# A change to a kernel

A Trainium2 kernel in raw Bass for eight cores. Each change is traced through the code before it is run; then its result is given, and at the end why.

## The inputs

From the reference program:

~~~python
D_MODEL = 1024
BATCH = 4
SEQ = 8192
DEPTH = 1
CHUNK = 64
MIX_WIDTH = D_MODEL
CONV_WIDTH = MIX_WIDTH // 2
CONV_GROUPS = 8
CONV_K = 3
GMLP_WIDTH = MIX_WIDTH - CONV_WIDTH
GMLP_HEADS = 8
GMLP_HEAD_DIM = GMLP_WIDTH // GMLP_HEADS
GMLP_BLOCK = 128
D_FF = 4 * D_MODEL
IN_PROJ = 3 * CONV_WIDTH + 2 * GMLP_WIDTH
EPS = 1e-6
kernel_name = "hybrid_conv_gmlp_parallel_block"
def setup_inputs(seed: int = 0) -> dict:
    key = jax.random.key(seed)
    ks = jax.random.split(key, 16)
    f32 = jnp.float32
    nrm = lambda k, shape, scale: (jax.random.normal(k, shape, f32) * scale)
    return {
        "x": jax.random.normal(ks[0], (BATCH, SEQ, D_MODEL), f32),
        "norm1_g": 1.0 + nrm(ks[1], (DEPTH, D_MODEL), 0.02),
        "w_in": nrm(ks[2], (DEPTH, D_MODEL, IN_PROJ), D_MODEL ** -0.5),
        "conv_w": nrm(ks[3], (DEPTH, CONV_WIDTH, CONV_K), CONV_K ** -0.5),
        "gmlp_ln_g": 1.0 + nrm(ks[4], (DEPTH, GMLP_WIDTH), 0.02),
        "gmlp_ln_b": nrm(ks[5], (DEPTH, GMLP_WIDTH), 0.02),
        "gmlp_ws": nrm(ks[6], (DEPTH, GMLP_HEADS, GMLP_BLOCK, GMLP_BLOCK), GMLP_BLOCK ** -0.5),
        "gmlp_bs": 1.0 + nrm(ks[7], (DEPTH, GMLP_HEADS, GMLP_BLOCK), 0.02),
        "out_norm_conv_g": 1.0 + nrm(ks[8], (DEPTH, CONV_WIDTH), 0.02),
        "out_norm_gmlp_g": 1.0 + nrm(ks[9], (DEPTH, GMLP_WIDTH), 0.02),
        "w_out": nrm(ks[10], (DEPTH, MIX_WIDTH, D_MODEL), MIX_WIDTH ** -0.5),
        "norm2_g": 1.0 + nrm(ks[11], (DEPTH, D_MODEL), 0.02),
        "w_up": nrm(ks[12], (DEPTH, D_MODEL, D_FF), D_MODEL ** -0.5),
        "w_down": nrm(ks[13], (DEPTH, D_FF, D_MODEL), D_FF ** -0.5),
        "final_g": 1.0 + nrm(ks[14], (D_MODEL,), 0.02),
    }
~~~

## The kernel

This version passes the check below. Parts that the changes do not touch are left out, as marked.

~~~python
import contextlib
import itertools
import numpy as np
import concourse.bass as bass
import concourse.mybir as mybir
from concourse.bass_utils import run_bass_kernel_spmd
F32 = mybir.dt.float32
BF16 = mybir.dt.bfloat16
ALU = mybir.AluOpType
AF = mybir.ActivationFunctionType
NCORES = 8
D = 1024
SEQ = 8192
BATCH = 4
TOK = SEQ * BATCH // NCORES
MT = 512
NMT = TOK // MT
NGRP = NMT // 2
EPS = 1e-6
NPRM = 52
HW = 32
HM = MT // 2
SB = 7
G1, G2, GF, GCONV, GGM, GLN, BLN, CW = 0, 8, 16, 24, 28, 32, 36, 40
class Queue:
    def __init__(self, e):
        self.e = e
        self.had = {}
    def wait_ge(self, sem, value):
        if value > self.had.get(id(sem), 0):
            self.e.wait_ge(sem, value)
            self.had[id(sem)] = value
def step(work, n=1):
    for _ in itertools.islice(work, n):
        pass
def sum_counts():
    order = [("ya", 0), ("yb", 0), ("n2", 0), ("n2", 1), ("n1", 2), ("fn", 0)]
    for g in range(1, NGRP):
        a, b = 2 * g, 2 * g + 1
        order += [("n1", b), ("ya", a), ("yb", a), ("ya", b), ("yb", b), ("n2", a), ("n2", b), ("fn", a - 1)]
        if g < NGRP - 1:
            order.append(("n1", a + 2))
        order.append(("fn", a))
    out, sq, ad = {}, 0, 0
    for i, key in enumerate(order):
        n = 4 if key[0][0] == "y" else 8
        out[key] = (i, sq, ad, n)
        sq, ad = sq + n, ad + n - 1
    return out
def root_counts():
    order = []
    for g in range(NGRP):
        a, b = 2 * g, 2 * g + 1
        order += [("ya", a), ("yb", a), ("ya", b), ("yb", b)]
        if g > 0:
            order.append(("fn", a - 1))
        order.append(("fn", a))
    order += [("t", 0), ("t", 1)]
    return {key: i for i, key in enumerate(order)}
def build_program():
    nc = bass.Bass("TRN2", target_bir_lowering=False)
    xT = nc.dram_tensor("xT", [NMT, 128, 8 * MT], F32, kind="ExternalInput").ap()
    xh = nc.dram_tensor("xh", [128, 8, HW], F32, kind="ExternalInput").ap()
    prm_d = nc.dram_tensor("prm", [128, NPRM], F32, kind="ExternalInput").ap()
    bsf_d = nc.dram_tensor("bsf", [128, 4, 128], F32, kind="ExternalInput").ap()
    wst_d = nc.dram_tensor("wst", [128, 8, 128], F32, kind="ExternalInput").ap()
    wv = nc.dram_tensor("wv", [128, 8, 512], F32, kind="ExternalInput").ap()
    w_in = nc.dram_tensor("w_in", [D, 2560], F32, kind="ExternalInput").ap()
    w_out = nc.dram_tensor("w_out", [D, D], F32, kind="ExternalInput").ap()
    w_up = nc.dram_tensor("w_up", [D, 4096], F32, kind="ExternalInput").ap()
    w_down = nc.dram_tensor("w_down", [4096, D], F32, kind="ExternalInput").ap()
    oT = nc.dram_tensor("oT", [NMT, 128, 8 * MT], F32, kind="ExternalOutput").ap()
    def cut(w):
        return w.rearrange("(k p) n -> p k n", p=128)
# ... lines 75 to 79 left out
    NPIECE = len(pieces)
    SUMS = sum_counts()
    ROOTS = root_counts()
    U = {}
    es = contextlib.ExitStack()
    with es:
        def sb(name, shape, dt):
            return es.enter_context(nc.sbuf_tensor(name, shape, dt))
        def sem(name):
            return es.enter_context(nc.semaphore(name))
        X = [sb(f"X{i}", [128, 8, MT], F32) for i in range(3)]
        HT = sb("HT", [128, 2, 8, MT], BF16)
        SQF = [sb(f"SQF{i}", [128, MT], F32) for i in range(2)]
        SACC = [sb(f"SACC{i}", [128, MT], F32) for i in range(2)]
        SSUM = [sb(f"SSUM{i}", [128, MT], BF16) for i in range(2)]
        RS = [sb(f"RS{i}", [128, MT], F32) for i in range(2)]
        RSF = [sb(f"RSF{i}", [128, MT], F32) for i in range(2)]
        R2 = [sb(f"R2{i}", [128, MT], F32) for i in range(2)]
        MS = [sb(f"MS{i}", [128, MT], F32) for i in range(2)]
        Z = [sb(f"Z{i}", [128, MT + 2], F32) for i in range(2)]
        ZT = sb("ZT", [128, 4, 2], F32)
        YA = sb("YA", [128, 4, MT], F32)
        YB = sb("YB", [128, 4, MT], F32)
        VH = sb("VH", [128, 4, MT], BF16)
        ATY = sb("ATY", [128, 16, MT], BF16)
        RL = [sb(f"RL{i}", [128, MT], F32) for i in range(4)]
        RING = [sb(f"RING{i}", [128, 8, 1024], BF16) for i in range(4)]
        PRM = sb("PRM", [128, NPRM], F32)
        BIAS = sb("BIAS", [128, 4, 128], F32)
        WST = sb("WST", [128, 8, 128], BF16)
        ONESD = sb("ONESD", [128, 128], BF16)
        ONESE = sb("ONESE", [128, 128], BF16)
        ONE1 = sb("ONE1", [128, 64], BF16)
        EPST = sb("EPST", [128, 1], F32)
        LNE = sb("LNE", [128, 2, 4], F32)
        LNS = sb("LNS", [128, 3, 4], F32)
        LNM = sb("LNM", [128, 4, 2], F32)
        BNS = sb("BNS", [128, 4, 6], F32)
        LNR = sb("LNR", [128, 4], F32)
        LNB = sb("LNB", [128, 4], F32)
        PS = [es.enter_context(nc.psum_tensor(f"PS{i}", [128, MT], F32)) for i in range(8)]
        XH = YB[:, 0, 0:8 * HW].rearrange("p (k j) -> p k j", k=8)
        RSH = YB[:, 1, 0:HW]
        CH = YB[:, 2, 0:4 * HW].rearrange("p (c j) -> p c j", c=4)
        ZH = YB[:, 3, 0:4 * HW].rearrange("p (c j) -> p c j", c=4)
        SQH = ATY[:, 0, 0:8 * HW].rearrange("p (k j) -> p k j", k=8)
        HH = ATY[:, 1, 0:8 * HW].rearrange("p (k j) -> p k j", k=8)
        WSF = [RSF[i][:, :].rearrange("p (h i) -> p h i", h=4) for i in range(2)]
        VS = VH[:].rearrange("p t (u j) -> p (t u) j", u=2)
# ... lines 129 to 139 left out
        s_wvl = [sem(f"wv_landed{j}") for j in range(4)]
        s_wv = sem("wv_cast")
        s_w = [sem(f"w_landed{i}") for i in range(NPIECE)]
        s_wvp = sem("wv_piece_landed")
        s_wq = {(i, q): sem(f"wq_landed{i}_{q}") for i in (0, 1, 2, 4) for q in range(4 if i in (1, 4) else 2)}
        s_hta = [sem(f"ht_by_act{h}") for h in range(2)]
        s_htd = sem("ht_by_dve")
        s_pq = sem("squares_for_pe")
        s_sp = sem("pe_square_read")
        s_sq = sem("squares")
        s_ad = sem("square_adds")
        s_ss = sem("ssum_copied")
        s_r2 = sem("r2_done")
        s_lns = sem("v_sums")
        s_lnm = sem("v_variance")
        s_lnr = sem("v_rstd")
        s_lnb = sem("v_bias")
        s_vh = sem("v_normed")
        s_hh = sem("halo_normed")
# ... lines 159 to 173 left out
        def pcol(base, k):
            return PRM[:, base + k:base + k + 1]
        def ybuf(m, which):
            if m < 2 and which == "b":
                return X[2][:, 4 * m:4 * m + 4, :]
            return YA if (m == 0 or (m > 1 and which == "a")) else YB
        def vhat(m):
            return VH if m % 2 == 0 else ATY[:, 12:16, :]
# ... lines 182 to 191 left out
        def x_value(m):
            return 16 * (m // 3 + 1)
        def yn_value(m, which, c):
            return 8 * (m // 2) + (4 if which == "b" else 0) + c + 1
        def at_value(m, p, fc):
            return 32 * (m // 2) + 8 * p + fc + 1
        def root_unused(q, i):
            for (k, m), j in ROOTS.items():
                if j == i - 2 and k == "fn":
                    q.wait_ge(s_fn, 8 * m + 8)
                elif j == i - 2 and k[0] == "y":
                    q.wait_ge(s_yn[m % 2], yn_value(m, k[1], 3))
        def group_of(i, g):
            return 16 * g if i in (0, 1, 2) else 16 * (g + 1)
        block = es.enter_context(nc.Block())
        @block.tensor
        def _(e):
            q = Queue(e)
            taken = [0] * 8
            turn = [0]
            def take(key, b=None):
                if b is None:
                    b = turn[0]
                    turn[0] = (b + 1) % 7
                n = taken[b]
                taken[b] += 1
                U[key] = (b, n + 1)
                if n:
                    q.wait_ge(free[b], n)
                return PS[b], full[b]
# ... lines 222 to 231 left out
            def wait_w(i, g, qs):
                if i in (0, 1, 2) and g == 0 or i == 4 and g > 0:
                    for j in qs:
                        q.wait_ge(s_wq[i, j], 16 * (g if i == 4 else 1))
                else:
                    q.wait_ge(s_w[i], group_of(i, g))
            def project(ps, done, w, rhs, ks, kn=8):
                for k in ks:
                    ins = e.matmul(ps, lhsT=w(k), rhs=rhs(k), start=k == 0, stop=k == kn - 1)
                if ks[-1] == kn - 1:
                    ins.then_inc(done, 1)
            def stat(key, m):
                i, _sq, ad, n = SUMS[key, m]
                ps, done = take((key, m), SB)
                q.wait_ge(s_ad, ad + n - 1)
                ones = ONESE if n == 4 else ONESD
                e.matmul(ps[:, :], lhsT=ones[:, :], rhs=SSUM[i % 2][:, :], start=True, stop=True).then_inc(done, 1)
            def stat_le(m):
                if m < 2:
                    q.wait_ge(s_ss, m + 1)
                    src = SSUM[m]
                else:
                    src = SSUM[SUMS["n1", m][0] % 2]
                ps, done = take(("le", m), SB)
                for t in range(4):
                    ins = e.matmul(ps[:, HW * t:HW * (t + 1)], lhsT=src[:, 128 * t:128 * (t + 1)],
                                   rhs=ONESD[:, 0:HW], start=True, stop=True)
                ins.then_inc(done, 1)
            def first_stat(m, c, ps):
                q.wait_ge(s_pq, 8 * m + c + 1)
                ins = e.matmul(ps[0][:, :], lhsT=ONESD[:, :], rhs=ATY[:, 2 + c, :], start=c == 0, stop=c == 7)
                if c < 7:
                    ins.then_inc(s_sp, 1)
                else:
                    ins.then_inc(ps[1], 1)
            def warm(n, b):
                for _ in range(n):
                    e.matmul(PS[b][:, 0:128], lhsT=ONESD[:, :], rhs=ONESD[:, :], start=True, stop=True)
            def v_tile(m, ts, between=None):
                g, hm = m // 2, m % 2
                for t in ts:
                    if between:
                        between(t)
                    ps, done = take(("v", m, t))
                    for k in range(8):
                        wait_ht(m, False, k)
                        if t == 0 and k == 0 and g > 0:
                            q.wait_ge(s_wvp, 16 * g)
                        ins = e.matmul(ps[:, :], lhsT=HT[:, hm, k, t * 128:(t + 1) * 128], rhs=RING[0][:, k, 512:1024],
                                       start=k == 0, stop=k == 7)
                    ins.then_inc(done, 1)
            def conv_part(m, c, which):
                g, hm = m // 2, m % 2
                slot, off, qq = {"C": (1, 512, 2 + c // 2), "X": (0, 0, c // 2), "B": (1, 0, c // 2)}[which]
                ps, done = take((which, m, c))
                wait_w(slot, g, (qq,))
                wait_ht(m, False, 7)
                project(ps[:, :], done, lambda k: RING[slot][:, k, off + c * 128:off + (c + 1) * 128],
                        lambda k: HT[:, hm, k, :], range(8))
# ... lines 291 to 302 left out
            def conv_pair(m, cs):
                for which in "XC":
                    for c in cs:
                        conv_part(m, c, which)
                if m == 0:
                    halo_z(cs[0] // 2)
                for c in cs:
                    conv_part(m, c, "B")
            def su(m, c):
                g, hm = m // 2, m % 2
                vh = vhat(m)
                ps, done = take(("S", m, c))
                q.wait_ge(s_vh, 4 * m + 4)
                q.wait_ge(s_wsr, 1)
                for t in range(4):
                    for hh in range(2):
                        h = 2 * c + hh
                        ins = e.matmul(ps[64 * hh:64 * hh + 64, t * 128:(t + 1) * 128], lhsT=vh[:, t, h * 64:(h + 1) * 64],
                                       rhs=WST[:, h, :], start=True, stop=True)
                ins.then_inc(done, 1)
                ps, done = take(("U", m, c))
                wait_w(2, g, (c // 2,))
                project(ps[:, :], done, lambda k: RING[2][:, k, c * 128:(c + 1) * 128], lambda k: HT[:, hm, k, :], range(8))
            def y_stat_pe(m, which):
                ps, done = take(("y" + which, m), SB)
                for c in range(4):
                    q.wait_ge(s_pq, 16 + (4 if which == "b" else 0) + c + 1)
                    ins = e.matmul(ps[:, :], lhsT=ONESE[:, :], rhs=VH[:, c, :], start=c == 0, stop=c == 3)
                ins.then_inc(done, 1)
            def out_part(m, dc, es_, ps, done):
                q.wait_ge(s_yn[m % 2], yn_value(m, "b" if es_[-1] > 3 else "a", 3))
                project(ps[:, :], done, lambda k: RING[3][:, k, dc * 128:(dc + 1) * 128],
                        lambda k: ATY[:, (m % 2) * 8 + k, :], es_)
            def out_proj(m, stats, early=0):
                wait_w(3, m // 2, ())
                split = [take(("out", m, dc)) for dc in range(early)]
                for dc in range(early):
                    out_part(m, dc, range(0, 4), *split[dc])
                for dc in range(8):
                    if dc in stats:
                        stats[dc]()
                    if dc < early:
                        out_part(m, dc, range(4, 8), *split[dc])
                    else:
                        out_part(m, dc, range(8), *take(("out", m, dc)))
            def up(m, p, stats=()):
                hm = m % 2
                for fc in range(8):
                    if fc in stats:
                        stats[fc]()
                    ps, done = take(("up", m, p, fc))
                    wait_w(4 + 2 * p, m // 2, range(4))
                    for k in range(8):
                        wait_ht(m, True, k)
                        ins = e.matmul(ps[:, :], lhsT=RING[(4 + 2 * p) % 4][:, k, fc * 128:(fc + 1) * 128],
                                       rhs=HT[:, hm, k, :], start=k == 0, stop=k == 7)
                    ins.then_inc(done, 1)
# ... lines 360 to 363 left out
                def part(dc, ks, ps, done):
                    q.wait_ge(s_at[hm], at_value(m, p, ks[-1]))
                    project(ps[:, :], done, lambda k: RING[slot][:, k, dc * 128:(dc + 1) * 128],
                            lambda k: ATY[:, hm * 8 + k, :], ks)
# ... lines 368 to 442 left out
                su(1, c)
            for g in range(NGRP):
                a, b = 2 * g, 2 * g + 1
                last = g == NGRP - 1
                if g > 0:
                    v_tile(a, range(4))
                    for c in range(4):
                        for which in "CXB":
                            conv_part(a, c, which)
                    for c in range(4):
                        su(a, c)
                    v_tile(b, range(4), lambda t: stat("n1", b) if t == 3 else None)
                    for c in range(4):
                        for which in "CXB":
                            conv_part(b, c, which)
                            if c == 0:
                                {"C": stat_le, "X": lambda m: stat("ya", a), "B": lambda m: stat("yb", a)}[which](b)
                    for c in range(4):
                        su(b, c)
                if g == 0:
                    out_proj(a, {1: lambda: y_stat_pe(b, "a"), 5: lambda: y_stat_pe(b, "b")}, 4)
                else:
                    out_proj(a, {4: lambda: stat("ya", b), 7: lambda: stat("yb", b)})
                out_proj(b, {}, 4)
                for p in range(4):
                    up(a, p, {1: lambda: stat("n2", a)} if p == 0 else {})
                    if p < 3:
                        if p == 0:
                            up(b, 0, {2: lambda: stat("n2", b)})
                        elif p == 1 and g > 0:
                            up(b, 1, {2: lambda: stat("fn", a - 1)})
                        else:
                            up(b, p)
# ... lines 476 to 488 left out
                def tail_part(dc, ks, ps, done):
                    q.wait_ge(s_at[1], at_value(b, 3, ks[-1]))
                    project(ps[:, 0:HM], done, lambda k: RING[slot][:, k, dc * 128:(dc + 1) * 128],
                            lambda k: ATY[:, 8 + k, lo:lo + HM], ks)
# ... lines 493 to 510 left out
        def _(e):
            q = Queue(e)
            own = [0]
            def mark(ins):
                ins.then_inc(s_dv, 1)
                own[0] += 1
                return own[0]
            def landed(key):
                b, n = U[key]
                q.wait_ge(full[b], n)
                return PS[b], free[b]
            def read_before(key):
                b, n = U[key]
                q.wait_ge(free[b], n)
            def adds(key, m):
                i, sq, ad, n = SUMS[key, m]
                acc = SACC[i % 2]
                for c in range(1, n):
                    q.wait_ge(s_sq, sq + c + 1)
                    j = ad + c - 1
                    if c > 1:
                        q.wait_ge(s_ad, j)
                    if c < n - 1:
                        dst = acc
                    else:
                        dst = SSUM[i % 2]
                        before = [k for k, v in SUMS.items() if v[0] == i - 2]
                        for k in before:
                            b, u = U[("le", k[1]) if k[0] == "n1" else k]
                            q.wait_ge(full[b], u)
                        if i < 2:
                            b, u = U["le", i]
                            q.wait_ge(full[b], u)
                    e.tensor_tensor(out=dst[:, :], in0=acc[:, :], in1=SQF[j % 2][:, :], op=ALU.add).then_inc(s_ad, 1)
                    yield
            def y_root(m, which):
                ps, done = landed(("y" + which, m))
                r = RS[ROOTS["y" + which, m] % 2]
                root_unused(q, ROOTS["y" + which, m])
                e.scalar_tensor_tensor(out=r[:, :], in0=MS[m % 2][:, :], scalar=EPS, in1=ps[:, :], op0=ALU.mult,
                                       op1=ALU.add).then_inc(done, 1)
            def y_scale(m, which):
                src = ybuf(m, which)
                gb, eb = (GCONV, 0) if which == "a" else (GGM, 4)
                i = ROOTS["y" + which, m]
                for c in range(4):
                    q.wait_ge(s_rs, i + 1)
                    e.scalar_tensor_tensor(out=ATY[:, (m % 2) * 8 + eb + c, :], in0=src[:, c, :], scalar=pcol(gb, c),
                                           in1=RS[i % 2][:, :], op0=ALU.mult, op1=ALU.mult).then_inc(s_yn[m % 2], 1)
                    yield
            def final_scale(m):
                i = ROOTS["fn", m]
                for k in range(8):
                    q.wait_ge(s_rs, i + 1)
                    e.scalar_tensor_tensor(out=X[m % 3][:, k, :], in0=X[m % 3][:, k, :], scalar=pcol(GF, k),
                                           in1=RS[i % 2][:, :], op0=ALU.mult, op1=ALU.mult).then_inc(s_fn, 1)
                    yield
            def ln_eps(m):
                ps, done = landed(("le", m))
                v = ps[:, 0:4 * HW].rearrange("p (t j) -> p t j", t=4)
                if m > 1:
                    q.wait_ge(s_lnm, 2 * (m - 2) + 2)
                e.tensor_scalar(out=LNE[:, m % 2, :], in0=v[:, :, 0], scalar1=8.0 * EPS if m < 2 else EPS,
                                scalar2=EPS * EPS, op0=ALU.mult, op1=ALU.add).then_inc(done, 1)
            def v_variance_sums(m, u):
                ts = slice(2 * u, 2 * u + 2)
                q.wait_ge(s_lns, 8 * (m - 2) + 4 * u + 4)
                q.wait_ge(s_lnb, 2 * m - 2 + u + 1)
                w = mark(e.tensor_scalar(out=LNM[:, ts, 0], in0=LNS[:, 0, ts], scalar1=1.0 / 512.0, scalar2=None,
                                         op0=ALU.mult))
                q.wait_ge(s_dv, w)
                w = mark(e.tensor_tensor(out=LNS[:, 2, ts], in0=LNM[:, ts, 0], in1=LNM[:, ts, 0], op=ALU.mult))
                q.wait_ge(s_dv, w)
                mark(e.scalar_tensor_tensor(out=LNM[:, ts, 1], in0=LNS[:, 1, ts], scalar=1.0 / 512.0,
                                            in1=LNS[:, 2, ts], op0=ALU.mult, op1=ALU.subtract))
            def v_variance(m, u):
                ts = slice(2 * u, 2 * u + 2)
                q.wait_ge(s_dv, own[0])
                read_before(("le", m))
                e.tensor_tensor(out=LNM[:, ts, 1], in0=LNM[:, ts, 1], in1=LNE[:, m % 2, ts],
                                op=ALU.add).then_inc(s_lnm, 1)
            def v_bias(m, u):
                ts = slice(2 * u, 2 * u + 2)
                q.wait_ge(s_lnr, 2 * m + u + 1)
                e.scalar_tensor_tensor(out=LNB[:, ts], in0=LNM[:, ts, 0], scalar=-1.0, in1=LNR[:, ts], op0=ALU.mult,
                                       op1=ALU.mult).then_inc(s_lnb, 1)
            def v_bn(m, t):
                ps, done = landed(("v", m, t))
                if m > 0:
                    q.wait_ge(s_dv, own[0])
                w = mark(e.bn_stats(out=BNS[:, t, :], in_=ps[:, :]))
                return w
            def v_bn2(m, t, w):
                q.wait_ge(s_dv, w)
                if m > 0:
                    q.wait_ge(s_lnb, t // 2 + 1)
                mark(e.bn_aggr(out=LNM[:, t, :], in_=BNS[:, t, :]))
# ... lines 608 to 612 left out
            def take_rl():
                i = rl[0]
                rl[0] = (i + 1) % 4
                if i in rl_read:
                    read_before(rl_read[i])
                return i
            def conv_c(m, c):
                i = take_rl()
                rl_read[i] = ("X", m, c)
                ps, done = landed(("C", m, c))
                q.wait_ge(s_r2, m + 1)
                e.tensor_tensor(out=RL[i][:, :], in0=ps[:, :], in1=R2[m % 2][:, :], op=ALU.mult).then_inc(done, 1)
                return i
# ... lines 626 to 636 left out
            def conv_join(m, c, z):
                zb = Z[z % 2]
                q.wait_ge(s_dv, tail_of[c])
                w = mark(e.tensor_copy(out=zb[:, 0:2], in_=ZT[:, c, :]))
                q.wait_ge(s_dv, w)
                read_before(("X", m, c))
                tail_of[c] = mark(e.tensor_copy(out=ZT[:, c, :], in_=zb[:, MT:MT + 2]))
                return w
# ... lines 645 to 654 left out
            def conv_b(m, c, w):
                y = ybuf(m, "a")
                ps, done = landed(("B", m, c))
                q.wait_ge(s_dv, w)
                e.tensor_tensor(out=y[:, c, :], in0=ps[:, :], in1=y[:, c, :], op=ALU.mult).then_inc(done, 1)
            def conv(m, behind):
                z = w = 0
                for c in range(4):
                    i = conv_c(m, c)
                    z1 = conv_x(m, c, i)
                    w1 = conv_join(m, c, z1)
                    if c > 0:
                        conv_b(m, c - 1, conv_taps(m, c - 1, z, w))
                    z, w = z1, w1
                    behind(c)
                conv_b(m, 3, conv_taps(m, 3, z, w))
            def conv_pair(m, cs, work=(), n=0):
# ... lines 672 to 687 left out
                for c, w in zip(cs, ww):
                    conv_b(m, c, w)
            def su(m, c, work=(), n=0):
                i = take_rl()
                rl_read[i] = ("U", m, c)
                y = ybuf(m, "b")
                ps, done = landed(("S", m, c))
                bias = BIAS[:, c, :].unsqueeze(1).broadcast_to([128, 4, 128])
                e.scalar_tensor_tensor(out=RL[i][:, :].rearrange("p (t i) -> p t i", t=4),
                                       in0=ps[:, :].rearrange("p (t i) -> p t i", t=4), scalar=pcol(GLN, c), in1=bias,
                                       op0=ALU.mult, op1=ALU.add).then_inc(done, 1)
                step(work, n and 1)
                ps, done = landed(("U", m, c))
                read_before(("S", m, c))
                e.tensor_tensor(out=y[:, c, :], in0=ps[:, :], in1=RL[i][:, :], op=ALU.mult).then_inc(done, 1)
                step(work, n - 1 if n else 0)
            added = {}
            def add_x(key, m, dc):
                ps, done = landed(key)
                if (m, dc) in added:
                    read_before(added[m, dc])
                added[m, dc] = key
                e.tensor_tensor(out=X[m % 3][:, dc, :], in0=ps[:, :], in1=X[m % 3][:, dc, :], op=ALU.add).then_inc(done, 1)
            def out_proj(m, work, n):
                for dc in range(8):
                    add_x(("out", m, dc), m, dc)
                    step(work, n)
            ups = [0]
            def up(m, p, work=(), skip=0):
                hm = m % 2
                for fc in range(8):
                    r = ups[0]
                    ups[0] += 1
                    if r >= 4:
                        was = relu_order[r - 4]
                        q.wait_ge(s_at[was[0] % 2], at_value(*was))
                    relu_order.append((m, p, fc))
                    if r % 4 in rl_read:
                        read_before(rl_read.pop(r % 4))
                    ps, done = landed(("up", m, p, fc))
                    q.wait_ge(s_rsf, m + 1)
                    e.scalar_tensor_tensor(out=RL[r % 4][:, :], in0=ps[:, :], scalar=0.0, in1=RSF[hm][:, :], op0=ALU.max,
                                           op1=ALU.mult).then_inc(done, 1)
                    if fc >= skip:
                        step(work)
            relu_order = []
            def down(m, p, work=(), skip=0):
                for dc in range(8):
                    add_x(("dn", m, p, dc), m, dc)
                    if dc >= skip:
                        step(work)
# ... lines 739 to 743 left out
            def cast_wv(k):
                q.wait_ge(s_wvl[k // 2], 16)
                e.tensor_copy(out=RING[0][:, k, 512:1024], in_=X[2][:, k, :]).then_inc(s_wv, 1)
            def gain(m, k):
                q.wait_ge(s_x[m][k // 2], 16)
                e.tensor_scalar(out=HT[:, m, k, :], in0=X[m][:, k, :], scalar1=pcol(G1, k), scalar2=None,
                                op0=ALU.mult).then_inc(s_htd, 1)
# ... lines 751 to 780 left out
            def halo(k):
                q.wait_ge(s_hr, 1)
                e.scalar_tensor_tensor(out=HH[:, k, :], in0=XH[:, k, :], scalar=pcol(G1, k), in1=RSH, op0=ALU.mult,
                                       op1=ALU.mult).then_inc(s_hh, 1)
# ... lines 785 to 848 left out
            for g in range(NGRP):
                a, b = 2 * g, 2 * g + 1
                last = g == NGRP - 1
                if g > 0:
                    v_variance_sums(a, 0)
                    v_variance(a, 0)
                    v_bias(a, 0)
                    v_variance_sums(a, 1)
                    v_variance(a, 1)
                    v_bias(a, 1)
                    n1b = adds("n1", b)
                    conv(a, lambda c: step(n1b, 1 if c > 0 else 0))
                    for c in range(4):
                        su(a, c, n1b, 1)
                    step(n1b, 8)
                    step(adds("ya", a), 3)
                    work = adds("yb", a)
                    step(work, 2)
                    ln_eps(b)
                    v_variance_sums(b, 0)
                    v_variance(b, 0)
                    step(work, 1)
                    y_root(a, "a")
                    scale_a, scale_b = y_scale(a, "a"), y_scale(a, "b")
                    step(scale_a, 2)
                    v_bias(b, 0)
                    step(scale_a, 2)
                    v_variance_sums(b, 1)
                    v_variance(b, 1)
                    v_bias(b, 1)
                    def behind(c):
                        if c == 0:
                            y_root(a, "b")
                        else:
                            step(scale_b, 1 if c < 3 else 2)
                    conv(b, behind)
                    for c in range(4):
                        su(b, c)
                    step(adds("ya", b), 3)
                work = adds("yb", b) if g > 0 else iter(())
                add_x(("out", a, 0), a, 0)
                step(work, 1)
                add_x(("out", a, 1), a, 1)
                step(work, 2)
                add_x(("out", a, 2), a, 2)
                y_root(b, "a")
                add_x(("out", a, 3), a, 3)
                work = y_scale(b, "a")
                add_x(("out", a, 4), a, 4)
# ... lines 898 to 952 left out
        def _(e):
            q = Queue(e)
            own = [0]
            def mark(ins):
                ins.then_inc(s_ac, 1)
                own[0] += 1
                return own[0]
            def landed(key):
                b, n = U[key]
                q.wait_ge(full[b], n)
                return PS[b], free[b]
            def read_before(key):
                b, n = U[key]
                q.wait_ge(free[b], n)
            def squares(key, m, src, made):
                i, sq, ad, n = SUMS[key, m]
                for c in range(n):
                    made(c)
                    if c == 0:
                        dst = SACC[i % 2]
                        before = [v for v in SUMS.values() if v[0] == i - 2]
                        for v in before:
                            q.wait_ge(s_ad, v[2] + v[3] - 1)
                    else:
                        j = ad + c - 1
                        dst = SQF[j % 2]
                        if j > 1:
                            q.wait_ge(s_ad, j - 1)
                    e.activation(out=dst[:, :], in_=src[:, c, :], func=AF.Square).then_inc(s_sq, 1)
                    yield
            def y_squares(m, which):
                return squares("y" + which, m, ybuf(m, which),
                               lambda c: read_before(("B" if which == "a" else "U", m, c)))
            def x_landed(m):
                return lambda c: q.wait_ge(s_x[m % 3][c // 2], x_value(m))
            def n1_root(m):
                hm = m % 2
                ps, done = landed(("n1", m))
                w = mark(e.activation(out=R2[hm][:, :], in_=ps[:, :], func=AF.Ln, bias=EPST[:, :], scale=1.0))
                if m < 2:
                    e.activation(out=SSUM[m][:, :], in_=ps[:, :], func=AF.Identity).then_inc(s_ss, 1)
                e.activation(out=MS[hm][:, :], in_=ps[:, :], func=AF.Identity, bias=EPST[:, :], scale=1.0).then_inc(done, 1)
                q.wait_ge(s_ac, w)
                e.activation(out=R2[hm][:, :], in_=R2[hm][:, :], func=AF.Exp, scale=-1.0).then_inc(s_r2, 1)
            def y_root(m, which):
                r = RS[ROOTS["y" + which, m] % 2]
                read_before(("y" + which, m))
                w = mark(e.activation(out=r[:, :], in_=r[:, :], func=AF.Ln))
                q.wait_ge(s_ac, w)
                e.activation(out=r[:, :], in_=r[:, :], func=AF.Exp, scale=-0.5).then_inc(s_rs, 1)
            def fn_root(m):
                i = ROOTS["fn", m]
                r = RS[i % 2]
                root_unused(q, i)
                ps, done = landed(("fn", m))
                e.activation(out=r[:, :], in_=ps[:, :], func=AF.Ln, bias=EPST[:, :], scale=1.0).then_inc(done, 1)
                read_before(("fn", m))
                e.activation(out=r[:, :], in_=r[:, :], func=AF.Exp, scale=-0.5).then_inc(s_rs, 1)
            def n2_root(m):
                r = RSF[m % 2]
                ps, done = landed(("n2", m))
                e.activation(out=r[:, :], in_=ps[:, :], func=AF.Ln, bias=EPST[:, :], scale=1.0).then_inc(done, 1)
                read_before(("n2", m))
                e.activation(out=r[:, :], in_=r[:, :], func=AF.Exp, scale=-0.5).then_inc(s_rsf, 1)
            def gain(m, base, k):
                e.activation(out=HT[:, m % 2, k, :], in_=X[m % 3][:, k, :], func=AF.Identity,
                             scale=pcol(base, k)).then_inc(s_hta[m % 2], 1)
            def gains1(m):
                for k in range(8):
                    q.wait_ge(s_x[m % 3][k // 2], x_value(m))
                    landed(("up", m - 2, 3, 7))
                    gain(m, G1, k)
                    yield
            def gains2(m):
                for k in range(8):
                    landed(("U", m, 3))
                    read_before(("out", m, k))
                    gain(m, G2, k)
                    yield
            def v_root(m, u):
                ts = slice(2 * u, 2 * u + 2)
                q.wait_ge(s_lnm, 2 * m + u + 1)
                w = mark(e.activation(out=LNR[:, ts], in_=LNM[:, ts, 1], func=AF.Ln))
                q.wait_ge(s_ac, w)
                e.activation(out=LNR[:, ts], in_=LNR[:, ts], func=AF.Exp, scale=-0.5).then_inc(s_lnr, 1)
            def v_norm(m, t):
                ps, done = landed(("v", m, t))
                q.wait_ge(s_lnb, 2 * m + t // 2 + 1)
                vn[0] += 1
                w = 4 * m + t + 1
                ins = e.activation(out=vhat(m)[:, t, :], in_=ps[:, :], func=AF.Identity, bias=LNB[:, t:t + 1],
                                   scale=LNR[:, t:t + 1])
                ins.then_inc(done, 1)
            vn = [0]
            def v_done():
                e.activation(out=LNS[:, 2, 0:1], in_=EPST[:, :], func=AF.Identity).then_inc(s_vh, 4)
            def v_sums(m, t):
                ps, done = landed(("v", m, t))
                vh = vhat(m)
                if t == 0:
                    q.wait_ge(s_lnm, 2 * m)
                w = e.activation(out=vh[:, t, :], in_=ps[:, :], func=AF.Identity, accum_out=LNS[:, 0, t:t + 1])
                w.then_inc(s_lns, 1)
                q.wait_ge(s_lns, 8 * (m - 2) + 2 * t + 1)
                w = e.activation(out=vh[:, t, :], in_=ps[:, :], func=AF.Square, accum_out=LNS[:, 1, t:t + 1])
                w.then_inc(s_lns, 1)
            def tap(m, c):
                read_before(("X", m, c))
                if m > 1:
                    q.wait_ge(s_yn[(m - 1) % 2], yn_value(m - 1, "a", c))
                e.activation(out=ybuf(m, "a")[:, c, :], in_=Z[zs[0] % 2][:, 2:2 + MT], func=AF.Identity,
                             scale=pcol(CW, 3 * c + 2)).then_inc(s_tap, 1)
                zs[0] += 1
            zs = [0]
            ups = [0]
            def relu2(m, p, work=(), n=0, roots=None):
                hm = m % 2
                for fc in range(8):
# ... lines 1071 to 1077 left out
                    else:
                        landed(("out", m, 7))
                    e.activation(out=ATY[:, hm * 8 + fc, :], in_=RL[r % 4][:, :], func=AF.Square).then_inc(s_at[hm], 1)
                    step(work, n)
            for j in range(4):
                e.dma_start(out=X[2][:, 2 * j:2 * j + 2, :], in_=wv[:, 2 * j:2 * j + 2, :]).then_inc(s_wvl[j], 16)
            q.wait_ge(s_cst, 1)
            e.activation(out=LNB[:, 0:1], in_=EPST[:, :], func=AF.Ln).then_inc(s_eps, 1)
            q.wait_ge(s_prm, 16)
            def sq_pe(m, c):
                if m == 1:
                    if c < 7:
                        q.wait_ge(s_sp, c + 1)
                    else:
                        landed(("n1", 0))
                e.activation(out=ATY[:, 2 + c, :], in_=X[m][:, c, :], func=AF.Square).then_inc(s_pq, 1)
            for j in range(4):
                q.wait_ge(s_x[0][j], 16)
# ... lines 1096 to 1098 left out
            q.wait_ge(s_xh, 16)
            e.activation(out=SQH, in_=XH, func=AF.Square).then_inc(s_hq, 1)
            for c in range(2):
                q.wait_ge(s_x[1][c // 2], 16)
# ... lines 1103 to 1109 left out
            ps, done = landed(("hn",))
            e.activation(out=RSH, in_=ps[:, 0:HW], func=AF.Ln, bias=EPST[:, :], scale=1.0).then_inc(done, 1)
            read_before(("hn",))
            e.activation(out=RSH, in_=RSH, func=AF.Exp, scale=-0.5).then_inc(s_hr, 1)
            v_norm(0, 0)
            v_norm(0, 1)
# ... lines 1116 to 1125 left out
            def halo_c(hc):
                ps, done = landed(("hz", hc))
                v = ps[:, 0:4 * HW].rearrange("p (c j) -> p c j", c=2)
                e.activation(out=CH[:, 2 * hc:2 * hc + 2, :], in_=v[:, :, 0:HW], func=AF.Identity).then_inc(s_ch, 1)
            tap(0, 0)
            halo_c(0)
# ... lines 1132 to 1140 left out
            def y_sq_pe(which, c):
                read_before(("B" if which == "a" else "U", 1, c))
                if which == "a":
                    landed(("S", 0, 3))
                else:
                    landed(("ya", 1))
                e.activation(out=VH[:, c, :], in_=ybuf(1, which)[:, c, :], func=AF.Square).then_inc(s_pq, 1)
            yb0 = y_squares(0, "b")
            step(yb0, 4)
# ... lines 1150 to 1152 left out
            tap(1, 2)
            tap(1, 3)
            y_root(0, "b")
            y_sq_pe("a", 2)
            y_sq_pe("a", 3)
            for g in range(NGRP):
                a, b = 2 * g, 2 * g + 1
                last = g == NGRP - 1
                if g > 0:
                    for t in range(4):
                        v_sums(a, t)
                    v_root(a, 0)
                    v_norm(a, 0)
                    v_norm(a, 1)
                    v_root(a, 1)
                    v_norm(a, 2)
                    v_norm(a, 3)
                    v_done()
                    w1 = gains1(b)
                    w2 = squares("n1", b, X[b % 3], x_landed(b))
                    for c in range(4):
                        tap(a, c)
                        step(w1, 2)
                        step(w2, 2)
                    step(y_squares(a, "a"), 4)
                    n1_root(b)
                    step(y_squares(a, "b"), 4)
                    v_sums(b, 0)
                    v_sums(b, 1)
                    y_root(a, "a")
                    v_root(b, 0)
                    v_sums(b, 2)
                    v_sums(b, 3)
                    v_norm(b, 0)
                    v_norm(b, 1)
                    v_root(b, 1)
                    v_norm(b, 2)
                    v_norm(b, 3)
                    v_done()
                    tap(b, 0)
                    y_root(a, "b")
                    tap(b, 1)
                    tap(b, 2)
                    tap(b, 3)
                    step(y_squares(b, "a"), 4)
                    step(y_squares(b, "b"), 4)
                    w1 = gains2(a)
                    step(w1, 1)
                    y_root(b, "a")
                    step(w1, 3)
                    y_root(b, "b")
                else:
                    w1 = gains2(a)
                    step(w1, 1)
                    y_root(b, "a")
# ... lines 1208 to 1242 left out
            for hf in range(2):
                lo, hi = hf * HM, (hf + 1) * HM
                for dc in range(8):
                    read_before(("tl", hf, dc))
                    if hf == 1:
                        if dc < 7:
                            q.wait_ge(s_sp, 7 + 7 + dc + 1)
                        else:
                            landed(("ts", 0))
                    e.activation(out=VS[:, dc, :], in_=X[b % 3][:, dc, lo:hi], func=AF.Square).then_inc(s_ts, 1)
                i = ROOTS["t", hf]
                root_unused(q, i)
                ps, done = landed(("ts", hf))
                e.activation(out=RS[i % 2][:, 0:HM], in_=ps[:, 0:HM], func=AF.Ln, bias=EPST[:, :], scale=1.0).then_inc(done, 1)
                read_before(("ts", hf))
                e.activation(out=RS[i % 2][:, 0:HM], in_=RS[i % 2][:, 0:HM], func=AF.Exp, scale=-0.5).then_inc(s_rs, 1)
        @block.gpsimd
        def _(e):
            q = Queue(e)
            def consumed(key):
                b, n = U[key]
                q.wait_ge(full[b], n)
# ... lines 1265 to 1282 left out
            def quarter(i, j):
                e.dma_start(out=RING[i % 4][:, :, 256 * j:256 * (j + 1)],
                            in_=pieces[i][:, :, 256 * j:256 * (j + 1)]).then_inc(s_wq[i, j], 16)
            def whole(i, g):
                slot_free(i, g)
                if i == 0:
                    e.dma_start(out=RING[0][:, :, 512:1024], in_=wv).then_inc(s_wvp, 16)
                    e.dma_start(out=RING[0][:, :, 0:512], in_=wx).then_inc(s_w[0], 16)
                    return
                n = 512 if i == 2 else 1024
                e.dma_start(out=RING[i % 4][:, :, 0:n], in_=pieces[i]).then_inc(s_w[i], 16)
# ... lines 1294 to 1325 left out
        def _(e):
            q = Queue(e)
            def load_x(m):
                xb = m % 3
                for j in range(4):
                    if m > 2:
                        q.wait_ge(s_st[xb][j], 16 * (m // 3))
                    src = xT[m, :, 2 * MT * j:2 * MT * (j + 1)].rearrange("p (k t) -> p k t", k=2)
                    e.dma_start(out=X[xb][:, 2 * j:2 * j + 2, :], in_=src).then_inc(s_x[xb][j], 16)
            def store_x(m):
                dst = oT[m].rearrange("p (k t) -> p k t", k=8)
                for j in range(4):
                    q.wait_ge(s_fn, 8 * m + 2 * j + 2)
                    e.dma_start(out=dst[:, 2 * j:2 * j + 2, :], in_=X[m % 3][:, 2 * j:2 * j + 2, :]).then_inc(s_st[m % 3][j], 16)
            src = xT[0].rearrange("p (k t) -> p k t", k=8)
            for j in range(4):
                e.dma_start(out=X[0][:, 2 * j:2 * j + 2, :], in_=src[:, 2 * j:2 * j + 2, :]).then_inc(s_x[0][j], 16)
                if j == 0:
                    e.dma_start(out=PRM[:, :], in_=prm_d).then_inc(s_prm, 16)
# ... lines 1345 to 1378 left out
_CACHE = {}
# ... lines 1380 to 1383 left out
    def cols(v, n):
        return f(v).reshape(n, 128).T
# ... lines 1386 to 1433 left out
~~~

## The check

Each version is built for the chip and then run in the instruction-level simulator with its race detector on. The run must end, and the outputs must be finite and agree with the reference within bounds. A version can fail by a data race, a semaphore race, a deadlock, NaN or inf, wrong values, a read of memory that it has not written, or a refusal by the build. The simulator fills memory that was never written with NaN and refuses most reads of bytes that still belong to an earlier tile.

## Change 1, to the kernel above

~~~diff
--- before.py
+++ after.py
@@ -41,11 +41,11 @@
         if g < NGRP - 1:
             order.append(("n1", a + 2))
         order.append(("fn", a))
-    out, sq, ad = {}, 0, 0
+    out, ad = {}, 0
     for i, key in enumerate(order):
         n = 4 if key[0][0] == "y" else 8
-        out[key] = (i, sq, ad, n)
-        sq, ad = sq + n, ad + n - 1
+        out[key] = (i, ad, n)
+        ad += n - 1
     return out
 def root_counts():
     order = []
@@ -146,6 +146,7 @@
         s_htd = sem("ht_by_dve")
         s_pq = sem("squares_for_pe")
         s_sp = sem("pe_square_read")
+        s_sf = sem("first_squares")
         s_sq = sem("squares")
         s_ad = sem("square_adds")
         s_ss = sem("ssum_copied")
@@ -241,7 +242,7 @@
                 if ks[-1] == kn - 1:
                     ins.then_inc(done, 1)
             def stat(key, m):
-                i, _sq, ad, n = SUMS[key, m]
+                i, ad, n = SUMS[key, m]
                 ps, done = take((key, m), SB)
                 q.wait_ge(s_ad, ad + n - 1)
                 ones = ONESE if n == 4 else ONESD
@@ -449,20 +450,23 @@
                     for c in range(4):
                         for which in "CXB":
                             conv_part(a, c, which)
+                    stat("n1", b)
                     for c in range(4):
+                        if c == 2:
+                            stat_le(b)
                         su(a, c)
-                    v_tile(b, range(4), lambda t: stat("n1", b) if t == 3 else None)
+                    v_tile(b, range(4), lambda t: stat("ya", a) if t == 2 else None)
                     for c in range(4):
                         for which in "CXB":
                             conv_part(b, c, which)
-                            if c == 0:
-                                {"C": stat_le, "X": lambda m: stat("ya", a), "B": lambda m: stat("yb", a)}[which](b)
+                            if c == 0 and which == "C":
+                                stat("yb", a)
                     for c in range(4):
                         su(b, c)
                 if g == 0:
                     out_proj(a, {1: lambda: y_stat_pe(b, "a"), 5: lambda: y_stat_pe(b, "b")}, 4)
                 else:
-                    out_proj(a, {4: lambda: stat("ya", b), 7: lambda: stat("yb", b)})
+                    out_proj(a, {2: lambda: stat("ya", b), 5: lambda: stat("yb", b)})
                 out_proj(b, {}, 4)
                 for p in range(4):
                     up(a, p, {1: lambda: stat("n2", a)} if p == 0 else {})
@@ -523,11 +527,13 @@
                 b, n = U[key]
                 q.wait_ge(free[b], n)
             def adds(key, m):
-                i, sq, ad, n = SUMS[key, m]
+                i, ad, n = SUMS[key, m]
                 acc = SACC[i % 2]
                 for c in range(1, n):
-                    q.wait_ge(s_sq, sq + c + 1)
                     j = ad + c - 1
+                    if c == 1:
+                        q.wait_ge(s_sf, i + 1)
+                    q.wait_ge(s_sq, j + 1)
                     if c > 1:
                         q.wait_ge(s_ad, j)
                     if c < n - 1:
@@ -856,19 +862,17 @@
                     v_variance_sums(a, 1)
                     v_variance(a, 1)
                     v_bias(a, 1)
-                    n1b = adds("n1", b)
-                    conv(a, lambda c: step(n1b, 1 if c > 0 else 0))
+                    work = itertools.chain(adds("n1", b), adds("ya", a), adds("yb", a))
+                    step(work, 1)
+                    conv(a, lambda c: step(work, 2))
                     for c in range(4):
-                        su(a, c, n1b, 1)
-                    step(n1b, 8)
-                    step(adds("ya", a), 3)
-                    work = adds("yb", a)
-                    step(work, 2)
-                    ln_eps(b)
+                        su(a, c, work, 0 if c == 1 else 1)
+                        if c == 2:
+                            ln_eps(b)
+                    step(work, 9)
+                    y_root(a, "a")
                     v_variance_sums(b, 0)
                     v_variance(b, 0)
-                    step(work, 1)
-                    y_root(a, "a")
                     scale_a, scale_b = y_scale(a, "a"), y_scale(a, "b")
                     step(scale_a, 2)
                     v_bias(b, 0)
@@ -876,16 +880,19 @@
                     v_variance_sums(b, 1)
                     v_variance(b, 1)
                     v_bias(b, 1)
+                    work = itertools.chain(adds("ya", b), adds("yb", b))
                     def behind(c):
                         if c == 0:
                             y_root(a, "b")
+                        elif c < 3:
+                            step(scale_b, 2)
                         else:
-                            step(scale_b, 1 if c < 3 else 2)
+                            step(work, 1)
                     conv(b, behind)
                     for c in range(4):
-                        su(b, c)
-                    step(adds("ya", b), 3)
-                work = adds("yb", b) if g > 0 else iter(())
+                        su(b, c, work, 2 if c == 0 else 0 if c == 1 else 1)
+                if g == 0:
+                    work = iter(())
                 add_x(("out", a, 0), a, 0)
                 step(work, 1)
                 add_x(("out", a, 1), a, 1)
@@ -965,20 +972,22 @@
                 b, n = U[key]
                 q.wait_ge(free[b], n)
             def squares(key, m, src, made):
-                i, sq, ad, n = SUMS[key, m]
+                i, ad, n = SUMS[key, m]
                 for c in range(n):
                     made(c)
                     if c == 0:
                         dst = SACC[i % 2]
                         before = [v for v in SUMS.values() if v[0] == i - 2]
                         for v in before:
-                            q.wait_ge(s_ad, v[2] + v[3] - 1)
+                            q.wait_ge(s_ad, v[1] + v[2] - 1)
+                        done = s_sf
                     else:
                         j = ad + c - 1
                         dst = SQF[j % 2]
                         if j > 1:
                             q.wait_ge(s_ad, j - 1)
-                    e.activation(out=dst[:, :], in_=src[:, c, :], func=AF.Square).then_inc(s_sq, 1)
+                        done = s_sq
+                    e.activation(out=dst[:, :], in_=src[:, c, :], func=AF.Square).then_inc(done, 1)
                     yield
             def y_squares(m, which):
                 return squares("y" + which, m, ybuf(m, which),
@@ -1159,26 +1168,40 @@
                 a, b = 2 * g, 2 * g + 1
                 last = g == NGRP - 1
                 if g > 0:
-                    for t in range(4):
-                        v_sums(a, t)
+                    w1 = gains1(b)
+                    w2 = squares("n1", b, X[b % 3], x_landed(b))
+                    step(w1, 2)
+                    step(w2, 2)
+                    v_sums(a, 0)
+                    v_sums(a, 1)
+                    step(w1, 2)
+                    step(w2, 1)
+                    v_sums(a, 2)
                     v_root(a, 0)
+                    v_sums(a, 3)
                     v_norm(a, 0)
                     v_norm(a, 1)
                     v_root(a, 1)
+                    tap(a, 0)
+                    step(w1, 2)
+                    step(w2, 1)
                     v_norm(a, 2)
                     v_norm(a, 3)
                     v_done()
-                    w1 = gains1(b)
-                    w2 = squares("n1", b, X[b % 3], x_landed(b))
-                    for c in range(4):
-                        tap(a, c)
-                        step(w1, 2)
-                        step(w2, 2)
-                    step(y_squares(a, "a"), 4)
+                    tap(a, 1)
+                    step(w1, 2)
+                    step(w2, 4)
+                    tap(a, 2)
+                    ya, yb = y_squares(a, "a"), y_squares(a, "b")
+                    step(ya, 2)
+                    tap(a, 3)
                     n1_root(b)
-                    step(y_squares(a, "b"), 4)
+                    step(ya, 2)
+                    step(yb, 2)
                     v_sums(b, 0)
+                    step(yb, 1)
                     v_sums(b, 1)
+                    step(yb, 1)
                     y_root(a, "a")
                     v_root(b, 0)
                     v_sums(b, 2)
@@ -1186,16 +1209,19 @@
                     v_norm(b, 0)
                     v_norm(b, 1)
                     v_root(b, 1)
+                    tap(b, 0)
+                    y_root(a, "b")
                     v_norm(b, 2)
                     v_norm(b, 3)
                     v_done()
-                    tap(b, 0)
-                    y_root(a, "b")
+                    ya, yb = y_squares(b, "a"), y_squares(b, "b")
+                    step(ya, 1)
                     tap(b, 1)
                     tap(b, 2)
+                    step(ya, 1)
                     tap(b, 3)
-                    step(y_squares(b, "a"), 4)
-                    step(y_squares(b, "b"), 4)
+                    step(ya, 2)
+                    step(yb, 4)
                     w1 = gains2(a)
                     step(w1, 1)
                     y_root(b, "a")
~~~

### Trace

1. Hunks in order.
 - `sum_counts`: tuples become (i, ad, n).
 - New semaphore `s_sf`.
 - PE `stat` unpacks three values.
 - PE loop: `stat("n1", b)` goes before `su(a, 0)`, `stat_le(b)` before `su(a, 2)`, `stat("ya", a)` before v tile 2 of b, `stat("yb", a)` after C(b,0). `ya`/`yb` of b go to out_proj dc 2 and 5. All use bank 7.
 - DVE `adds`: waits on `s_sf` and `s_sq`.
 - DVE loop: chained `work`, earlier `ln_eps(b)`, `y_root(a, "a")` before the b variance, `scale_b` split 2+2.
 - ACT `squares`: two semaphores.
 - ACT loop: gains, squares, v sums, taps and norms interleaved.

2. Do the new counts name the right squares? The order gives n1,3: i=6, ad=34; ya,2: 7, 41; yb,2: 8, 44; ya,3: 9, 47; yb,3: 10, 50. Each key adds n-1 to `ad`, and `s_sq` now rises once per square after the first, so square c of a key raises it to ad+c = j+1. `q.wait_ge(s_sq, j + 1)` with j = ad+c-1 matches. The first square of key i raises `s_sf` to i+1, and c == 1 waits `i + 1`. For i=0: `s_sf` 1, `s_sq` 1, 2, 3. Last of ya,3: j=49, wait 50. Both semaphores are raised on ACT alone, whose queue the Trainium skill describes as strict FIFO. The counts need the keys squared in table order: `w2` runs 2+1+1+4 = 8, then `ya` 2+2, `yb` 2+1+1, then `ya` and `yb` of b. The order holds.

3. Are SACC and SQF still protected? The tuple indices became `v[1] + v[2] - 1`, i.e. ad+n-1. For i=8 that waits 34+7 = 41 from key 6. SQF keeps `q.wait_ge(s_ad, j - 1)`, which covers the add that read the same buffer two earlier. Both still cover their readers.

4. Can the head of g=1 (a=2, b=3) deadlock? ACT does gains 0-1, squares 0-1, v_sums 0-1, gains 2-3, square 2 (j=35, needs s_ad 34, all older adds), v_sums 2, then v_root(a,0). DVE's `v_variance_sums(a, 0)` needs `s_lns` 4, raised by the first two v_sums. The third and fourth sums write LNS columns 2 and 3, disjoint from `ts` 0:2. v_root(a,1) precedes tap(a,0), so DVE reaches `step(work, 1)`: add 1 needs squares 0 and 1, already issued. The earlier wait for X[0] needs tile 0 stored; its final scale lies in unprinted lines, but the old adds of n1 inside conv needed the same landing, and no DVE work between those places supplies it. The wait closes.

5. Conv of a, by hand. DVE c=0: conv_x(0) lets tap(a,0) go, after which square 3 (j=36) needs s_ad 35, true after the first add. `step(work, 2)` makes adds 2 and 3 and needs square 3, which follows tap(a,0) only. At c=1, tap(a,1) follows conv_x(1); the X1 and B1 banks are those of v tiles 1 and 2, freed by v_norm(a,1) and v_norm(a,2), and v_norm(a,2) waits only for v_bias(a,1), already done. Squares 4-5 need s_ad 36, 37; 6-7 need 38, 39. Adds 4 and 5 bring 39. c=2 makes adds 6 and 7: s_ad 41.

6. Does c=3 close a cycle? It adds ya 1 and 2. Square ya 2 sits on ACT after `n1_root(b)`, which needs PE's `stat("n1", b)`. PE reaches it after B(a,3), whose bank was X(a,1)'s, long freed; it waits s_ad 41, already made. tap(a,3) needs conv_x(3), done before `behind(3)`. Square ya 2 needs conv_b(2), also before `behind(3)`. Square ya 3 needs conv_b(3), after it, but only add ya 3 in `su(a, 0)` needs that square. No cycle.

7. su of a. `stat_le(b)` takes bank 7 after `n1_root`'s second read frees it; `ln_eps(b)` follows `su(a, 2)`, while PE needs only S and U banks freed by conv. yb add 1 (in su 2) needs U(a,0) and U(a,1): freed. yb add 2 stands between S and U of su(a,3) and needs square yb 2, which follows `v_sums(b, 0)`. Can v tile 0 of b run while U(a,3) is unread? Counting S0 as 0, v0 is 8 and takes U0's bank; v1 takes S1's. Both are free. Square yb 3 then waits for U(a,3), and `step(work, 9)` finishes the chain. The last yb add overwrites SSUM[0], with `U[("le", k[1]) ...]` waited, so PE's LN read is complete.

8. `stat("ya", a)` before v2 needs bank 7 freed by `ln_eps(b)` and s_ad 44, both earlier on DVE. DVE `y_root(a, "a")` then precedes the b variance, which needs v_sums(b,0) and (b,1), issued before ACT's y_root. Scales then wait `s_rs` from that ACT root. This closes.

9. Conv of b. PE C, X, B of c=0 take banks of U2, S3, U3. `stat("yb", a)` needs bank 7 freed by `y_root(a, "a")`. ACT's tap(b,0) needs conv_x(0) only; its `y_root(a, "b")` meets DVE's in `behind(0)`. B1 and C2 take banks of v2 and v3, freed by v_norm directly after. Square ya(b) 0 stands before tap(b,1) and needs conv_b(0), which needs tap(b,0) alone. Square 1 needs conv_b(1), which needs tap(b,1). `behind(3)` makes the first add from these two. tap overwriting YA keeps its `s_yn` wait. `scale_b` ends in `behind(2)`, and `su(b, 0)` waits for its own read of the S bank, issued after those scales, before it writes YB, so YB is read before that write.

10. su(b): adds are 2, 0, 1, 1 after one in conv, five in all; `su(b, 0)` needs squares 2 and 3 of ya only. The sixth comes after `add_x(("out", a, 0), ...)`, needing U(b,3), done. `stat("ya", b)` at dc 2 waits s_ad 50 and a freed bank 7; `stat("yb", b)` at dc 5 waits for `y_root(b, "a")`, which follows add_x of dc 2. For g=0 `work` is `iter(())` as before.

11. Small LN buffers: v_done(a) writes LNS[2,0]; DVE's next write of it waits `s_lns` raised by later ACT work. LNR and LNB are rewritten only after `s_lnm` or `s_lnr` steps that follow the earlier norms. gains1(b) keeps `landed(("up", m - 2, 3, 7))` for HT. conv_x, conv_taps and wait_ht are partly unprinted; their call order is unchanged.

12. No fault followed from any step. The riskiest new wait is yb add 2 between S and U of su(a,3), closed by the seven-bank rotation that gives v0 the bank of U(a,0). The forecast is a pass.

Verdict before the run: it passes the check (chance of passing: 90 in 100).

### Result

The version passed the check.

## Why change 1 passed

A near version deadlocked:

~~~text
DeadlockException: Deadlock detected!
simulate(): machine quiescent with 5 timeline(s) still parked — deadlock:
  Core 0: DVE waits for ACT, ACT waits for DVE.
  Core 0: DVE is stuck at I-8644 (EventSemaphore, just before kernel.py:601): v_rstd (Sem191) is 5 and must be >= 6. ACT I-11715 (Activation, kernel.py:1046) would add 1, but comes 5 instructions after I-11710, where ACT is stuck; 10 more instructions would add to it.
[cut]
~~~

From that version to this one:

~~~diff
--- before.py
+++ after.py
@@ -867,5 +867,5 @@
                     conv(a, lambda c: step(work, 2))
                     for c in range(4):
-                        su(a, c, work, 1)
+                        su(a, c, work, 0 if c == 1 else 1)
                         if c == 2:
                             ln_eps(b)
@@ -891,5 +891,5 @@
                     conv(b, behind)
                     for c in range(4):
-                        su(b, c, work, 1 if c > 0 else 0)
+                        su(b, c, work, 2 if c == 0 else 0 if c == 1 else 1)
                 if g == 0:
                     work = iter(())
@@ -1182,6 +1182,6 @@
                     v_norm(a, 0)
                     v_norm(a, 1)
+                    v_root(a, 1)
                     tap(a, 0)
-                    v_root(a, 1)
                     step(w1, 2)
                     step(w2, 1)
@@ -1197,8 +1197,6 @@
                     tap(a, 3)
                     n1_root(b)
-                    step(ya, 1)
-                    step(yb, 1)
-                    step(ya, 1)
-                    step(yb, 1)
+                    step(ya, 2)
+                    step(yb, 2)
                     v_sums(b, 0)
                     step(yb, 1)
@@ -1223,8 +1221,6 @@
                     step(ya, 1)
                     tap(b, 3)
-                    step(ya, 1)
-                    step(yb, 1)
-                    step(ya, 1)
-                    step(yb, 3)
+                    step(ya, 2)
+                    step(yb, 4)
                     w1 = gains2(a)
                     step(w1, 1)
~~~

The order whose reversal gives the message above is `v_root(a, 1)` ahead of `tap(a, 0)` on ACT, which the version before the change also had.

On DVE, `v_bias(a, 1)` comes before `step(work, 1)` and `conv(a, ...)`. It waits `s_lnr` for `2 * m + u + 1`, which is 6 at m = 2, u = 1. On ACT, `tap(a, 0)` does `read_before(("X", m, c))`, so it needs DVE's read of X(a,0), inside `conv`. `v_root(a, 1)` must therefore come ahead of `tap(a, 0)` in ACT's order, and here it does.

The near version put `tap(a, 0)` first. ACT then waits for a conv that DVE reaches only after `v_bias(a, 1)`, while DVE waits for the `v_root` queued behind that tap. The message fits: `v_rstd` is 5 (four roots for tiles 0 and 1, plus `v_root(a, 0)`) and must be 6. The ACT instruction I-11715 that would add 1 is the Exp of `v_root(a, 1)`, 5 instructions after the stuck I-11710. Counting back from it over the `s_ac` wait, the Ln, the `s_lnm` wait and the tap's activation, the fifth is a wait in `tap(a, 0)`.

The rule comes from the code, with the Trainium skill's statement that the ScalarE and VectorE queues are strict FIFO: a wait holds up everything queued after it on that engine.

On a chip. No chip run of this version is shown, and a pass in the simulator leaves that open.

The trace in hindsight. The forecast was right. Step 4 has the order behind the message: "v_root(a,1) precedes tap(a,0), so DVE reaches `step(work, 1)`" is exactly the order whose reversal deadlocked. The recounts hold: `ad` of 34, 41, 44, 47 and 50, the s_ad values 41, 44 and 50, the seven-bank positions, and the split of adds over conv and `su`.

Step 12 named a different wait, the second yb add in `su(a, 3)`, as the riskiest; that wait is closed, but the near run failed earlier, at the order in step 4.

Steps 5, 6 and 9 lean on `conv_x` and `conv_taps`, which are left out, and step 4 on the unprinted final scale of tile 0; the pass settles these for the simulator only.

To carry over. When work on one in-order engine is interleaved anew, check for each moved wait which instruction on the other engine satisfies it, and whether that engine must first pass a wait whose increment is queued behind the moved one.
